# A change to a kernel

A Trainium2 kernel in Tile. Each change is traced through the code before it is run; then its result is given, and at the end why.

## The inputs

From the reference program:

~~~python
D_MODEL = 1024
BATCH = 1
SEQ = 128
DEPTH = 1
DEC_BATCH = 1
DEC_SEQ = 512
PAST_LEN = 128
GRID_W = 64
N_DIR = 2
D_LRU = 1024
LRU_HEADS = 16
LRU_BLOCK = D_LRU // LRU_HEADS
CONV_W = 4
LRU_C = 8.0
D_S5 = 512
S5_GROUP = 16
S5_GROUPS = D_S5 // S5_GROUP
S5_STATE = 64
D_FF = 2816
EPS = 1e-6
kernel_name = "hybrid_rglru_s5_diffusion_step"
~~~

The reference program's inputs, by name, type and shape:

~~~text
x_prompt: float32 [1, 128, 1024]
x_sample: float32 [1, 512, 1024]
c: float32 [1, 1024]
state_lru: float32 [1, 1, 2, 1024]
state_s5_re: float32 [1, 1, 2, 32, 64]
state_s5_im: float32 [1, 1, 2, 32, 64]
c_ctx: float32 [1024]
w_mod: float32 [1, 1024, 6144]
b_mod: float32 [1, 6144]
g_pre_mix: float32 [1, 1024]
g_post_mix: float32 [1, 1024]
g_pre_ffn: float32 [1, 1024]
g_post_ffn: float32 [1, 1024]
w_in: float32 [1, 1024, 2560]
conv_w: float32 [1, 4, 1024]
conv_b: float32 [1, 1024]
lru_w_r: float32 [1, 2, 16, 64, 64]
lru_b_r: float32 [1, 2, 1024]
lru_w_i: float32 [1, 2, 16, 64, 64]
lru_b_i: float32 [1, 2, 1024]
lru_lambda: float32 [1, 2, 1024]
s5_a_re: float32 [1, 2, 32, 64]
s5_a_im: float32 [1, 2, 32, 64]
s5_log_dt: float32 [1, 2, 32]
s5_b_re: float32 [1, 2, 32, 64, 16]
s5_b_im: float32 [1, 2, 32, 64, 16]
s5_c_re: float32 [1, 2, 32, 16, 64]
s5_c_im: float32 [1, 2, 32, 16, 64]
s5_d: float32 [1, 512]
s5_w_glu: float32 [1, 512, 512]
s5_b_glu: float32 [1, 512]
w_proj_lru: float32 [1, 1024, 1024]
w_proj_s5: float32 [1, 512, 1024]
w_gate: float32 [1, 1024, 2048]
b_gate: float32 [1, 2048]
w_out: float32 [1, 1024, 1024]
w_ff_in: float32 [1, 1024, 5632]
w_ff_out: float32 [1, 2816, 1024]
~~~

## The kernel

This version passes the check below. Parts that the changes do not touch are left out, as marked.

~~~python
import math
from collections import deque
from contextlib import ExitStack
import concourse.bass as bass
import concourse.tile as tile
from concourse import mybir
from concourse.masks import make_identity
from concourse._compat import with_exitstack
F32 = mybir.dt.float32
F32R = mybir.dt.float32r
AF = mybir.ActivationFunctionType
ALU = mybir.AluOpType
# ... lines 13 to 16 left out
NP = 128
NS = 512
T = NP + NS
HT = T // 2
TW = 648
TS = T + 2
# ... lines 23 to 33 left out
def hybrid_step_kernel(ctx: ExitStack, tc: tile.TileContext, A, y_prompt, y_sample, o_lru, o_re, o_im):
    nc = tc.nc
    PE, ACT, DVE, POOL, SP = nc.tensor, nc.scalar, nc.vector, nc.gpsimd, nc.sync
    ctx.enter_context(tc.manual_schedule())
    cp = ctx.enter_context(tc.tile_pool(name="const", bufs=1, side="left"))
    wp = ctx.enter_context(tc.tile_pool(name="weights", bufs=3, side="left"))
    hp = ctx.enter_context(tc.tile_pool(name="hn", bufs=2, side="left"))
    tp = ctx.enter_context(tc.tile_pool(name="tok", bufs=20, side="left"))
    psm = tc.tile_pool(name="ps", bufs=4, space=PSUM)
    ps = psm.__enter__()
    dp = ctx.enter_context(tc.tile_pool(name="dram", bufs=1, space=DRAM))
    def tt(out, a, b, op, eng=None):
        (eng or DVE).tensor_tensor(out=out, in0=a, in1=b, op=op)
    def act(out, in_, func, **kw):
        ACT.activation(out=out, in_=in_, func=func, **kw)
# ... lines 49 to 51 left out
        return ps.tile([128, 1024], F32, tag="q", name=name)
    def ttile(name, shape=(128, TW), dt=F32, pool=None):
        return (pool or tp).tile(list(shape), dt, tag="t", name=name)
# ... lines 55 to 75 left out
    POOL.memset(halfpi, math.pi / 2)
# ... lines 77 to 81 left out
    def keep_busy(n, src=None):
        q = psq("busy")
        src = ident if src is None else src
# ... lines 85 to 88 left out
    def unit(src, shape, split=True):
        units.append({"src": src, "shape": list(shape), "split": split})
        return len(units) - 1
    def fetch_to(n):
        while state["fetched"] < min(n, state["cap"]):
            u = units[state["fetched"]]
            pool, tag, bufs = u.get("rawpool", (wp, "raw", 4))
            u["raw"] = pool.tile(u["shape"], F32, tag=tag, bufs=bufs, name="raw")
            SP.dma_start(out=u["raw"], in_=u["src"])
            state["fetched"] += 1
    def split_next(eng=None, lo_eng=None, late=None):
        while state["split"] < len(units):
            i = state["split"]
            u = units[i]
            state["split"] += 1
            if not u["split"]:
                continue
            fetch_to(i + 1)
            pool, bufs = u.get("pool", (wp, 3))
            u["hi"] = pool.tile(u["shape"], F32R, tag="wh", bufs=bufs, name="wh")
            u["lo"] = pool.tile(u["shape"], F32R, tag="wl", bufs=bufs, name="wl")
            if eng is None:
                act(u["hi"], u["raw"], AF.Copy)
            else:
                eng.tensor_copy(out=u["hi"], in_=u["raw"])
            if late is None:
                tt(u["lo"], u["raw"], u["hi"], ALU.subtract, lo_eng)
            else:
                late.append(lambda: tt(u["lo"], u["raw"], u["hi"], ALU.subtract))
            fetch_to(i + 5)
            return True
        return False
    def use(i, ahead=2, eng=None):
        while True:
            done = [j for j in range(state["split"], len(units)) if units[j]["split"]]
            nxt = done[0] if done else len(units)
            n_ahead = sum(units[j]["split"] for j in range(i + 1, nxt))
            if nxt > i and (n_ahead >= ahead or not done):
                break
            split_next(eng)
        return units[i]["hi"], units[i]["lo"]
    def split_act(hi, lo, src, hi_eng="act", lo_eng=None):
        if hi_eng == "act":
            act(hi, src, AF.Copy)
        else:
            hi_eng.tensor_copy(out=hi, in_=src)
        tt(lo, src, hi, ALU.subtract, lo_eng)
    def mtile(q, w, x, ks, first=True, last=True, halves=(0, 1), ht=HT):
        n = len(ks)
        for a, k in enumerate(ks):
            wh, wl = w[a]
            xh, xl = x[k]
            for b, (ww, xx) in enumerate(((wh, xh), (wh, xl), (wl, xh))):
                for h in halves:
                    e = xx.shape[-1] if h else ht
                    mm(q[:, 512 - ht + h * ht:512 - ht + e], ww, xx[:, h * ht:e],
                       first and a == 0 and b == 0, last and a == n - 1 and b == 2)
    def wblocks(i, n=KD, c0=0, ahead=2, eng=None):
        hi, lo = use(i, ahead, eng)
        return [(hi[:, k, c0:c0 + 128], lo[:, k, c0:c0 + 128]) for k in range(n)]
    def colmajor(w, c0, n=128):
        return w[:, c0:c0 + n].rearrange("(k p) c -> p k c", p=128)
    w_in, w_gate, w_mod = A["w_in"][0], A["w_gate"][0], A["w_mod"][0]
    w_plru, w_ps5, w_out = A["w_proj_lru"][0], A["w_proj_s5"][0], A["w_out"][0]
    w_ffi, w_ffo, w_glu = A["w_ff_in"][0], A["w_ff_out"][0], A["s5_w_glu"][0]
    U_XS = [unit(colmajor(w_in, 2048 + m * 128), (128, KD, 128)) for m in range(4)]
    U_G, U_MOD = [], {1: [], 2: []}
    def mod_units(g, k):
        for a in range(2):
            c0 = g * 2048 + a * 1024
            U_MOD[g].append(unit(w_mod[k * 128:(k + 1) * 128, c0:c0 + 1024], (128, 1024), split=False))
    GO = [m for m in range(16) if m != 7] + [7]
    for m in range(15):
        U_G.append(unit(colmajor(w_gate, GO[m] * 128), (128, KD, 128)))
        if 6 <= m < 14:
            mod_units(1, m - 6)
    U_XA, U_GA = [], []
    U_GLU = None
    for c in range(0, 8, 2):
        for j in range(2):
            U_XA.append(unit(colmajor(w_in, (c + j) * 128), (128, KD, 128)))
        for j in range(2):
            U_GA.append(unit(colmajor(w_in, 1024 + (c + j) * 128), (128, KD, 128)))
            if c + j == 1:
# ... lines 173 to 186 stand in the diff
            U_PL[part, m] = unit(colmajor(w_plru, m * 128), (128, KD, 128))
        elif part == "a":
            U_PL[part, m] = unit(w_plru[0:KP * 128, m * 128:(m + 1) * 128].rearrange("(k p) c -> p k c", p=128),
                                 (128, KP, 128))
        else:
            U_PL[part, m] = unit(w_plru[KP * 128:, 0:NP1 * 128].rearrange("(k p) c -> p k c", p=128),
                                 (128, KD - KP, NP1 * 128))
    U_FI = []
    for m in range(KFF):
        U_FI.append([unit(colmajor(w_ffi, c), (128, KD, 128), split=m < 3) for c in (m * 128, DFF + m * 128)])
    U_FO = [[unit(w_ffo[b * 256:(b + 1) * 256, h * 512:(h + 1) * 512].rearrange("(k p) c -> p k c", p=128),
                  (128, 2, 512)) for b in range(KFF // 2)] for h in range(2)]
    s5p = tc.tile_pool(name="s5", bufs=1, side="right")
    s5 = s5p.__enter__()
    stp = tc.tile_pool(name="start", bufs=1, side="right")
    st = stp.__enter__()
    crow = ttile("crow")[0:16, 0:128]
    SP.dma_start(out=crow[0:8], in_=A["c_ctx"].rearrange("(k p) -> k p", p=128))
    SP.dma_start(out=crow[8:16], in_=A["c"][0].rearrange("(k p) -> k p", p=128))
    lr = st.tile([64, N5], F32, name="lr")
    li = st.tile([64, N5], F32, name="li")
    ldt = st.tile([64, 1], F32, name="ldt")
    ACT.dma_start(out=ldt, in_=A["s5_log_dt"][0].rearrange("d (g o) -> (d g) o", o=1))
    ACT.dma_start(out=lr, in_=A["s5_a_re"][0].rearrange("d g p -> (d g) p"))
    ACT.dma_start(out=li, in_=A["s5_a_im"][0].rearrange("d g p -> (d g) p"))
    def htile(name, dt, n):
        return hp.tile([128, KD * TS], dt, tag="H", name=name)[:, 0:n]
    xall = htile("xall", F32, 5 * D).rearrange("p (i c) -> p i c", i=5)
    ball = htile("ball", F32, 5 * D)
    br = ball[0:64, 0:3072].rearrange("p (a b) -> p a b", a=3)
    for i in range(5):
        SP.dma_start(out=xall[:, i], in_=A["x_prompt"][0] if i == 0 else A["x_sample"][0, (i - 1) * 128:i * 128, :])
    def b_load():
        for i, nm in enumerate(("s5_b_re", "s5_b_im", "s5_b_re")):
            ACT.dma_start(out=br[:, i, :], in_=A[nm][0].rearrange("d g p h -> (d g) (p h)"))
    rows = ttile("rows")
    vrow, h0row, srow, brow = rows[:, 0:128], rows[0:64, 128:256], rows[0:16, 256:384], rows[0:56, 384:512]
    POOL.dma_start(out=brow[0:48], in_=A["b_mod"][0].rearrange("(k p) -> k p", p=128))
    POOL.dma_start(out=brow[48:56], in_=A["g_pre_mix"][0].rearrange("(k p) -> k p", p=128))
    VOFF = {}
    off = 0
    DVE.memset(vrow, 0.0)
    for name, n in (("g_pre_ffn", 8), ("conv_w", 32), ("conv_b", 8), ("s5_d", 4),
                    ("s5_b_glu", 4), ("b_gate", 16), ("lru_b_r", 16), ("lru_b_i", 16), ("lru_lambda", 16)):
        src = A[name][0]
        if len(src.shape) == 2:
            src = src.rearrange("a (k p) -> (a k) p", p=128)
        else:
            src = src.rearrange("(k p) -> k p", p=128)
        POOL.dma_start(out=vrow[off:off + n], in_=src)
        VOFF[name] = off
        off += n
    POOL.dma_start(out=srow, in_=A["state_lru"][0, 0].rearrange("d (k p) -> (d k) p", p=128))
    POOL.dma_start(out=h0row[0:32], in_=A["state_s5_re"][0, 0].rearrange("d (g a) p -> (d g) (a p)", a=2))
    POOL.dma_start(out=h0row[32:64], in_=A["state_s5_im"][0, 0].rearrange("d (g a) p -> (d g) (a p)", a=2))
    wm, wmg = {}, []
    def wm_load(a, k, tag):
        if tag == "gp1":
            if not wmg:
                wmg.append(s5.tile([128, 4, 1024], F32, tag="gp1", name="wmg"))
            t = wmg[0][:, k % 4]
        else:
            t = wp.tile([128, 1024], F32, tag=tag, bufs=4 if tag == "raw" else 3, name="wm")
        SP.dma_start(out=t, in_=w_mod[k * 128:(k + 1) * 128, a * 1024:(a + 1) * 1024])
        wm[a, k] = t
    for k, tag in enumerate(("raw", "raw", "wh", "wl", "wh", "wl", "wh", "wl")):
        wm_load(1, k, tag)
    fetch_to(2)
    cst = cp.tile([128, KD, 32], F32, name="cst")
    DVE.memset(cst, 0.0)
    ct_ = ttile("ctanh")[0:16, 0:128]
    act(ct_, crow, AF.Tanh, scale=0.5)
    DVE.scalar_tensor_tensor(out=ct_, in0=ct_, scalar=1.0, in1=crow, op0=ALU.add, op1=ALU.mult)
    q = psq("q_c")
    transpose(q[:, 0:16], ct_)
    DVE.tensor_scalar(out=cst[:, :, 0:2], in0=q[:, 0:16].rearrange("p (s k) -> p k s", s=2), scalar1=0.5,
                      scalar2=None, op0=ALU.mult)
    dt = st.tile([64, 1], F32, name="dt")
    act(dt, ldt, AF.Exp)
    rr = st.tile([64, 12, N5], F32, name="rr")
# ... lines 267 to 275 left out
    def b_layout(i):
# ... lines 277 to 280 left out
        late_b.append(lambda d: act(B2[i][d], qv[:, d], AF.Copy) if i else DVE.tensor_copy(out=B2[i][d], in_=qv[:, d]))
# ... lines 282 to 351 left out
    POOL.memset(BB[:, 64], 0.0)
# ... lines 353 to 355 left out
        Gt.append(s5.tile([128, 2, 16, 8, H5], F32, tag=f"gp{d}", name=f"Gt{d}"))
# ... lines 357 to 396 left out
        bg.append((1.2, lambda d=d: bn_make(d)))
        bg.append((2.1, lambda d=d: cmul(d, gslot(d, 0), bn[d], FST[:, 0, 64:96], FX)))
# ... lines 399 to 422 left out
    def mod0_done(a, q, fill=None):
        row = ttile("mrow")[:, 0:256]
        act(row, q[:, 0:256], AF.Copy)
# ... lines 426 to 436 left out
    def mod_step(g, k, w):
        if k == 0:
            mq[g] = psq("q_m")
        for j in range(4):
            mm(mq[g][32 * j:32 * j + 32, 0:512], cst[:, k, :],
               w[j // 2][:, (j % 2) * 512:(j % 2) * 512 + 512], k == 0, k == KD - 1)
# ... lines 443 to 453 left out
    def mod_row(g):
        row = ttile("mrow")[:, 0:512]
        act(row, mq[g][:, 0:512], AF.Copy)
        return row
    def mod_done(g, pre=None, row=None):
        row = mod_row(g) if row is None else row
# ... lines 460 to 472 left out
    def mod_raw(g, k):
        fetch_to(U_MOD[g][2 * k + 1] + 1)
        return [units[U_MOD[g][2 * k + a]]["raw"] for a in range(2)]
    def vec_columns():
# ... lines 477 to 481 left out
        act(V, q[:, 0:128], AF.Copy)
        act(h0, q[:, 128:144], AF.Copy)
        act(bmt, q[:, 144:200], AF.Copy)
        act(s0, q[:, 512:576].rearrange("p (a b) -> p a b", a=2), AF.Copy)
# ... lines 486 to 494 left out
    for k in range(KD + 1):
        if k < KD:
# ... lines 497 to 500 left out
            if k in (4, 6):
                DVE.tensor_copy(out=t[:, 0:T], in_=q[:, 0:T])
            else:
                act(t[:, 0:T], q[:, 0:T], AF.Copy)
# ... lines 505 to 514 left out
    split_next(late=late)
# ... lines 516 to 535 left out
    def hn_make(k):
        t = xnT[k]
        seg = ((0, NP), (NP, T))
        for s, (a, b) in enumerate(seg):
            act(hnh[:, k, a:b], t[:, a:b], AF.Copy, scale=sc[:, 0, k, s:s + 1])
# ... lines 541 to 546 left out
    split_next()
# ... lines 548 to 581 left out
    def c_tables():
        for i, dst in enumerate((P0, Q0)):
            q = psq("q_cc")
            for o in range(8):
                transpose(q[:, o * 128:(o + 1) * 128], cr[:, o, i:i + 2, :])
            dv = dst.rearrange("p g h -> p (g h)")
            if i == 0:
                act(dv[0:64], q[0:64], AF.Copy)
                act(dv[64:128], q[64:128], AF.Copy, scale=-1.0)
            else:
                act(dv, q, AF.Copy)
    Ud = dp.tile([G5, H5, 8, NCH], F32, name="Ud")
    U = [ttile(f"U{i}") for i in range(4)]
    def Ug(g):
        return U[g // 8][:, (g % 8) * NCH:(g % 8 + 1) * NCH]
    def shift(q, bias=None, eng=None):
        b = cp.tile([128, 2], F32, tag="shift", bufs=2, name="shift")
        if eng is DVE:
            DVE.tensor_copy(out=b, in_=q[:, 832:834])
        elif bias is None:
            act(b, q[:, 832:834], AF.Copy)
        else:
            act(b, q[:, 832:834], AF.Identity, bias=bias)
        return b
    def seg_act(out, q, func, b):
        for s, (lo_, hi_) in enumerate(((0, NP), (NP, T))):
            act(out[:, lo_:hi_], q[:, 192 + lo_:192 + hi_], func, bias=b[:, s:s + 1])
    def xs_out(m, q):
        xu = ttile("xu")
        v = xu.rearrange("p (j c) -> p j c", c=NCH)
        DVE.memset(v[:, :, 16:17], 0.0)
        b = shift(q)
        act(v[:, :, 0:16], q[:, 192:320].rearrange("p (c j) -> p j c", j=8), AF.Identity, bias=b[:, 0:1])
        DVE.tensor_scalar(out=v[:, :, 17:81], in0=q[:, 320:832].rearrange("p (j c) -> p j c", j=8),
                          scalar1=b[:, 1:2], scalar2=None, op0=ALU.add)
        SP.dma_start(out=Ud[8 * m:8 * m + 8].rearrange("g h j c -> (g h) (j c)"), in_=xu)
    def u_load(m):
        for j in range(8):
            SP.dma_start(out=U[m][16 * j:16 * j + 16].rearrange("h (g c) -> h g c", c=NCH),
                         in_=Ud[8 * m:8 * m + 8, :, j, :].rearrange("g h c -> h g c"))
    xq = [psq(f"q_xs{m}") for m in range(2)]
    qm = psq("q_m")
    for k in range(KD):
        for m in range(2):
            w = [(units[U_XS[m]]["hi"][:, k], units[U_XS[m]]["lo"][:, k])]
            mtile(xq[m], w, hn, [k], first=k == 0, last=k == KD - 1, halves=(0,))
        mod0_step(0, k, qm)
        if k == 3:
            w2 = wblocks(U_XS[2], ahead=0)
            bg_run(5.4)
    mod0_done(0, qm)
    for i, nm in enumerate(("s5_c_re", "s5_c_im", "s5_c_re")):
        SP.dma_start(out=cr[:, :, i, :], in_=A[nm][0].rearrange("d (o g) h p -> (g h) (d o) p", g=8))
    shv = mod0[:, 0]
    DVE.tensor_copy(out=hnh[:, :, T:TS], in_=shv)
    tt(hnl[:, :, T:TS], shv, hnh[:, :, T:TS], ALU.subtract)
    xq.append(psq("q_xs2"))
    mtile(xq[2], w2, hn, range(KD), halves=(0,))
    softplus_exp()
    bg_run(4)
    for m in range(2):
        mtile(xq[m], wblocks(U_XS[m], ahead=0), hn, range(KD), halves=(1,))
        if m == 0:
            split_next()
        bg_run(2.4 + 1.0 * m)
        if m:
            u_load(m - 1)
        xs_out(m, xq[m])
    mtile(xq[2], w2, hn, range(KD), halves=(1,))
    w = wblocks(U_XS[3])
    bg_run(2.4)
    u_load(1)
    xs_out(2, xq[2])
    q = psq("q_xs")
    mtile(q, w, hn, range(KD))
    bg_run(6.6)
    u_load(2)
    xs_out(3, q)
    c_tables()
    stp.__exit__(None, None, None)
    fp = tc.tile_pool(name="scan", bufs=1, side="right")
# ... lines 663 to 671 stand in the diff
            ACT.dma_start(out=gd[GO[m]], in_=g[:, 0:T])
        return g[:, 0:T]
    def state_stage(d):
        bmt = {}
        def prep(p):
            q = psq("q_bt")
            for e in range(2):
                for ri in range(2):
                    transpose(q[:, (e * 2 + ri) * 128:(e * 2 + ri + 1) * 128],
                              Gt[d][:, ri, 2 * p + e].rearrange("p j h -> p (j h)"))
            b = ttile("bmt")
            act(b[:, 0:512], q[:, 0:512], AF.Copy)
            bmt[p] = b
        prep(0)
        yield
        prep(1)
        for lo_, n in ((0, 6), (6, 6), (12, 4)):
            q = psq("q_s")
            for gp in range(lo_, lo_ + n):
                p, e = divmod(gp, 2)
                for ri in range(2):
                    for a in range(2):
                        o = (e * 2 + ri) * 128 + a * 64
                        c = ri * 512 + (gp - lo_) * NCH
                        mm(q[64 * a:64 * a + 64, c:c + NCH], bmt[p][:, o:o + 64], Ug(2 * gp + a), True, True)
                if e and p < 6:
                    prep(p + 2)
            bg_run(2.6 if n == 6 else 1.6)
            src = q.rearrange("p (r c) -> p r c", r=2)[:, :, 0:n * NCH].rearrange("p r (g c) -> p r g c", c=NCH)
            dst = F[:, :, 16 * d + lo_:16 * d + lo_ + n]
            if d == 0:
                DVE.tensor_copy(out=dst[:, 0, :, 1:82], in_=src[:, 0])
                act(dst[:, 1, :, 1:82], src[:, 1], AF.Copy)
            else:
                for r in range(2):
                    for a, b, o in ((0, 16, 1), (17, 81, 18)):
                        dv, sv = dst[:, r, :, o:o + b - a], src[:, r, :, a:b][:, :, ::-1]
                        if r == 0:
                            DVE.tensor_copy(out=dv, in_=sv)
                        else:
                            act(dv, sv, AF.Copy)
        yield
    def scan_setup():
        DVE.memset(F[:, :, :, 0:1], 0.0)
        DVE.tensor_copy(out=F[:, :, :, 17], in_=s0)
    t1 = fpool.tile([128, 2, 32, 2], F32, name="sc1")
    t2 = fpool.tile([128, 2, 32, 2], F32, name="sc2")
    def scan_step(c):
        if c < 16:
            Hc, Hn = F[:, :, :, c::17][:, :, :, 0:2], F[:, :, :, c + 1::17][:, :, :, 0:2]
            n = 2
        else:
            Hc, Hn = F[:, :, :, 17 + c:18 + c], F[:, :, :, 18 + c:19 + c]
            n = 1
        if n == 1:
            t = t1.rearrange("p a g c -> p (a g c)").rearrange("p (a b g) -> p a b g", a=2, b=2)
            h, o = Hc[:, :, :, 0], Hn[:, :, :, 0]
            tt(t, h.unsqueeze(1).to_broadcast([128, 2, 2, 32]), MX, ALU.mult)
            tt(o, o, t[:, :, 0], ALU.add)
            tt(o, o, t[:, :, 1], ALU.add)
            return
        a, b = t1[:, :, :, 0:n], t2[:, :, :, 0:n]
        re = PR[:, 8, 64:96].unsqueeze(1).unsqueeze(3).to_broadcast([128, 2, 32, n])
        im = AX[:, 1].unsqueeze(3).to_broadcast([128, 2, 32, n])
        tt(a, Hc, re, ALU.mult)
        tt(b, Hc[:, ::-1], im, ALU.mult)
        tt(Hn, Hn, a, ALU.add)
        tt(Hn, Hn, b, ALU.add)
    def p_step(d, k, ab):
        a, b = [t[:, 0:512].rearrange("p (g h) -> p g h", h=H5) for t in ab]
        s = slice(32 * d, 32 * d + 32)
        tt(a, P0[:, s], PR[:, k, s].unsqueeze(2).to_broadcast([128, 32, H5]), ALU.mult)
        tt(b, Q0[:, s], PI[:, k, s].unsqueeze(2).to_broadcast([128, 32, H5]), ALU.mult)
        tt(Pt[d][:, :, k - 1 if d else 8 - k, :], a, b, ALU.subtract)
    Kd = dp.tile([G5, 32, 15 * H5], F32, name="Kd")
    dmask = s5.tile([128, 8, H5], F32, name="dmask")
    dcol = s5.tile([128, 8], F32, name="dcol")
    def k_setup():
        POOL.memset(dcol, 0.0)
        for j in range(4):
            POOL.dma_start(out=dcol[32 * j:32 * j + 16],
                           in_=A["s5_d"][0].rearrange("(q j h o) -> j h q o", q=8, j=4, o=1)[j])
        for j in range(4):
            tt(dmask[32 * j:32 * j + 32],
               ident[32 * j:32 * j + 32, 32 * j:32 * j + 16].unsqueeze(1).to_broadcast([32, 8, H5]),
               dcol[32 * j:32 * j + 32].unsqueeze(2).to_broadcast([32, 8, H5]), ALU.mult, POOL)
    def k_stage(qi):
# ... lines 759 to 770 left out
        act(kt, q[:, 0:240], AF.Copy)
# ... lines 772 to 783 left out
        Pt.append(s5.tile([128, 32, 8, H5], F32, tag=f"gp{d}", name=f"Pt{d}"))
# ... lines 785 to 787 left out
    gate_job(0)
# ... lines 789 to 792 left out
    next(sg0)
    bg_run(1.0)
    next(sg0)
    p_start(0)
    for k in range(1, 9):
        bg.append((2.1, lambda k=k: p_step(0, k, pab)))
    for d in range(2):
        bg.append((2.1, lambda d=d: bb_make(d)))
    for m in range(1, 3):
        gate_job(m)
        bg_run(GB)
    bg_run(upto="G1")
    next(sg1)
    gate_job(3)
    bg_run(GB)
    next(sg1)
# ... lines 809 to 812 left out
        bg.append((2.1, lambda k=k: p_step(1, k, pab)))
# ... lines 814 to 816 left out
    for m in range(4, 14):
        gate_job(m)
# ... lines 819 to 821 left out
        if m < 12:
            mod_step(1, m - 4, mod_raw(1, m - 4))
# ... lines 824 to 833 left out
    def y_states(ct):
        Hst = []
        for d in range(2):
# ... lines 837 to 839 left out
            for ri in range(2):
                for a in range(2):
                    for (o, n, p0) in (((0, 81, 0),) if d == 0 else ((0, 16, 0), (17, 64, 17))):
# ... lines 843 to 846 left out
                        if (ri + a) % 2:
                            act(dv, sv, AF.Copy)
                        else:
                            DVE.tensor_copy(out=dv, in_=sv)
            if d:
                POOL.memset(hv[:, :, :, 16:17], 0.0)
            Hst.append(h)
        return Hst
    def y_mm(ct, tks, Hst):
        ysb = [ttile(f"ysb{a}") for a in range(2)]
        for half in range(2):
# ... lines 858 to 867 left out
            for a in range(2):
                src = q[0:NCH, 0:512].rearrange("p (g j h) -> p j g h", g=4, j=8)[:, ::-1][:, 4 * a:4 * a + 4]
                dst = ysb[a][0:NCH, 0:512].rearrange("p (j g h) -> p j g h", j=4, g=8)[:, :, 4 * half:4 * half + 4]
                if a:
                    act(dst, src, AF.Copy)
# ... lines 873 to 875 left out
    def y_out(ct, ysb):
# ... lines 877 to 883 left out
        act(v[:, NP:T].rearrange("p (a j c) -> p a j c", a=2, j=4), qv[:, :, :, 17:81], AF.Gelu_apprx_tanh)
# ... lines 885 to 901 left out
    def lru_x(c, q):
        x = ttile("xap", pool=lps[-1])
        POOL.memset(x[:, 0:2], 0.0)
        POOL.memset(x[:, 130:133], 0.0)
        POOL.memset(x[:, 645:648], 0.0)
# ... lines 907 to 918 left out
    def lru_ul(c):
# ... lines 920 to 922 left out
        act(uh, u, AF.Copy)
        tt(ul, u, uh, ALU.subtract)
        fr[c] += (uh, ul)
    def lru_w(c):
        wh = ttile("lwh", dt=F32R, pool=lp)[:, 0:512].rearrange("p (a c) -> p a c", a=4)
        wl = ttile("lwl", dt=F32R, pool=lp)[:, 0:512].rearrange("p (a c) -> p a c", a=4)
        act(wh, lw[c % 2], AF.Copy)
# ... lines 930 to 937 left out
    def lru_gelu(c, q):
        g = ttile("gel")[:, 0:T]
        seg_act(g, q, AF.Gelu_apprx_tanh, shift(q))
        gel[c] = g
    def lru_raw(c, q):
        g = ttile("gel")[:, 0:T]
# ... lines 944 to 947 left out
        u, uh, ul, wh, wl = fr[c]
# ... lines 949 to 960 left out
    def lru_iu(c):
        u = fr.pop(c)[0]
        for d in range(2):
            tt(bk[c][d, 1], bk[c][d, 1], u, ALU.mult)
    def lru_decay(cs, between=None, then=None):
        ta = {}
        for c in cs:
            for d in range(2):
                ta[c, d] = ttile("ta", pool=lp)[:, 0:644]
                act(ta[c, d], bk[c][d, 0], AF.Tanh, scale=sp[:, 0, d * 8 + c:d * 8 + c + 1])
        if between:
            between()
        for c in cs:
            for d in range(2):
                act(bk[c][d, 0], bk[c][d, 0], AF.Exp, scale=sp[:, 1, d * 8 + c:d * 8 + c + 1])
        if then:
            then()
        for c in cs:
            for d in range(2):
                t = ta[c, d]
                act(t, t, AF.Sqrt)
        return ta
    def lru_drive(ta, cs):
        for c in cs:
            for d in range(2):
                t = ta[c, d]
                DVE.scalar_tensor_tensor(out=t, in0=bk[c][d, 0], scalar=1.0, in1=t, op0=ALU.add, op1=ALU.mult)
                tt(bk[c][d, 1], bk[c][d, 1], t, ALU.mult)
    def lru_scan(c):
        r = bk.pop(c)
# ... lines 991 to 1000 left out
        hf, hb = h[0][:, 0:T], h[1][:, 0:T]
        tt(hf, hf, hb, ALU.add)
        bk[c] = hf
    def lru_mul(c):
        tt(bk[c], bk[c], gel.pop(c), ALU.mult)
    def lru_split(c):
        hf = bk.pop(c)
        yh = ttile(f"yah{c}", dt=F32R, pool=lp)[:, 0:T]
        yl = ttile(f"yal{c}", dt=F32R, pool=lp)[:, 0:T]
        act(yh, hf, AF.Copy)
        tt(yl, hf, yh, ALU.subtract)
        ya.append((yh, yl))
        dump(f"ya{c}", hf)
# ... lines 1014 to 1016 left out
    gate_job(14)
# ... lines 1018 to 1028 left out
            hst = y_states(ct + 1)
        xq = lru_xa(ct) if ct < 2 else lru_ga(ct - 2)
        y_out(ct, ysb)
        if ct < 2:
            xs0.append(lru_x(ct, xq))
        else:
            lru_gelu(ct - 2, xq)
    fp.__exit__(None, None, None)
    s5p.__exit__(None, None, None)
    lpool = tc.tile_pool(name="lru", bufs=27, side="right")
    lp = lpool.__enter__()
    lps.append(lp)
    for i in range(2):
        lw.append(lp.tile([128, 4, 128], F32, tag=f"lw{i}", bufs=1, name=f"lw{i}"))
        DVE.memset(lw[i], 0.0)
        lw_fetch(i)
    for ct in range(4):
        v = vs[ct]
        vh = ttile(f"vsh{ct}", dt=F32R, pool=lp)[:, 0:T]
        vl = ttile(f"vsl{ct}", dt=F32R, pool=lp)[:, 0:T]
        DVE.tensor_copy(out=vh, in_=v[:, 0:T])
        tt(vl, v[:, 0:T], vh, ALU.subtract)
        vsh.append((vh, vl))
    yf, ys = [], []
    def glu_job(m):
        q = psq("q_glu")
        mtile(q, wblocks(U_GLU[m // 2], 4, (m % 2) * 128), vsh, range(4))
        g = ttile("sg")[:, 0:T]
        act(g, q[:, 192:832], AF.Sigmoid, bias=vec("s5_b_glu", m))
        tt(g, g, vs[m][:, 0:T], ALU.mult)
        yf.append(g)
        dump(f"ys{m}", g)
    for m in range(4):
        glu_job(m)
        if m % 2:
            lru_conv(m // 2, xs0[m // 2])
            lru_ul(m // 2)
    softplus()
    for c in range(2):
        lru_w(c)
    for c in range(2, 8, 2):
        q = lru_xa(c)
        if c > 2:
            lru_scan(c - 4)
        xs = [lru_x(c, q)]
        q = lru_xa(c + 1)
        if c > 2:
            lru_scan(c - 3)
            lru_mul(c - 4)
            lru_mul(c - 3)
        lru_conv(c, xs[0])
        xs.append(lru_x(c + 1, q))
        lru_gates(c - 2)
        lru_gates(c - 1)
        lru_conv(c + 1, xs[1])
        gq = [lru_ga(c)]
        def front():
            lru_iu(c - 2)
            lru_iu(c - 1)
            for j in range(2):
                lru_ul(c + j)
            for j in range(2):
                lru_w(c + j)
            gq.append(lru_ga(c + 1, ahead=1))
        def s5_split():
            for m, g in enumerate(yf):
                yh = ttile(f"ysh{m}", dt=F32R)[:, 0:T]
                yl = ttile(f"ysl{m}", dt=F32R)[:, 0:T]
                act(yh, g, AF.Copy)
                tt(yl, g, yh, ALU.subtract)
                ys.append((yh, yl))
            split_next()
        if c < 6:
            ta = lru_decay((c - 2, c - 1), front, split_next)
        else:
            ta = lru_decay((c - 2, c - 1), None, lambda: [front(), s5_split()])
        lru_drive(ta, (c - 2, c - 1))
        if c > 2:
            lru_split(c - 4)
            lru_split(c - 3)
# ... lines 1109 to 1116 stand in the diff
    mp = []
# ... lines 1118 to 1126 stand in the diff
        w = [(hi[:, k - k0, c0:c0 + 128], lo[:, k - k0, c0:c0 + 128]) for k in ks]
        mtile(q, w, ya, ks, first, last)
    pl1 = []
    def pl_first(m):
        q = psq("q_pl")
        pl_mm(q, "a", m, range(KP))
# ... lines 1133 to 1157 stand in the diff
    lru_drive(ta, (6, 7))
    for c in (6, 7):
# ... lines 1160 to 1175 stand in the diff
    mt = {}
    def mix_add(m):
        tt(mp[m], pt[m], mp[m], ALU.add, POOL)
        dump(f"m{m}", mp[m])
    def mix_split(m):
        if m == 7:
            mix_add(m)
        mh = ttile(f"mh{m}", dt=F32R)[:, 0:T]
        ml = ttile(f"ml{m}", dt=F32R)[:, 0:T]
        act(mh, mp[m], AF.Copy)
        tt(ml, mp[m], mh, ALU.subtract)
        mt[m] = (mh, ml)
# ... lines 1188 to 1196 stand in the diff
                for i in range(NP1):
                    q = psq("q_pl")
                    pl_mm(q, "b", i, range(KP, KD))
                    tt(plp[:, i], q[:, 192:832], plp[:, i], ALU.add)
# ... lines 1201 to 1206 stand in the diff
                pt[m] = gts[:, m] if m < 7 else ttile("t7")[:, 0:T]
# ... lines 1208 to 1214 stand in the diff
            transpose(q[0:16, 0:128], nl.rearrange("p d k -> p (d k)"))
            nlo = ttile("nlo", pool=lp)
            DVE.tensor_copy(out=nlo[0:16, 0:128], in_=q[0:16, 0:128])
# ... lines 1218 to 1224 stand in the diff
    wo = wop.__enter__()
    for k in range(3, 8):
        units[U_WO[k]]["pool"] = (wo, 5)
    for k in range(6, 8):
        units[U_WO[k]]["rawpool"] = (wo, "x1", 2)
    G1 = [wo.tile([128, D], F32, tag=f"G1{s}", bufs=1, name=f"G1{s}") for s in range(2)]
    x1d = dp.tile([5, 128, D], F32, name="x1d")
    hn2h = htile("hn2h", F32R, KD * T).rearrange("p (k t) -> p k t", k=KD)
    hn2l = htile("hn2l", F32R, KD * T).rearrange("p (k t) -> p k t", k=KD)
    st2 = cp.tile([128, 5, 4], F32, name="st2")
    xr = {}
    def x_load(i):
        t = wo.tile([128, D], F32, tag="xr", bufs=2, name="xr")
        src = A["x_prompt"][0] if i == 0 else A["x_sample"][0, (i - 1) * 128:i * 128, :]
        SP.dma_start(out=t, in_=src)
        xr[i] = t
    def rstd(o, eng_sum):
        DVE.tensor_scalar(out=o, in0=eng_sum, scalar1=1.0 / D, scalar2=EPS, op0=ALU.mult, op1=ALU.add)
        DVE.reciprocal(out=o, in_=o)
        act(o, o, AF.Sqrt)
    xn2 = {}
    def wo_mm(i, mid):
        q = psq("q_wo")
        tok = slice(128 * i, 128 * i + 128)
        for k in range(KD):
            if k in mid:
                mid[k]()
            if i == 0:
                use(U_WO[k], min(3, 7 - k))
            wh, wl = use(U_WO[k], 0)
            mh, ml = mt[k]
            for b, (xx, ww) in enumerate(((mh, wh), (ml, wh), (mh, wl))):
                for h in range(2):
                    mm(q[:, h * 512:(h + 1) * 512], xx[:, tok], ww[:, h * 512:(h + 1) * 512],
                       k == 0 and b == 0, k == KD - 1 and b == 2)
        return q
    def wo_evac(i, q):
        s = min(i, 1)
        x1 = wo.tile([128, D], F32, tag="x1", bufs=2, name="x1")
        act(x1, q, AF.Square, accum_out=st2[:, i, 0:1])
        rstd(st2[:, i, 1:2], st2[:, i, 0:1])
        DVE.scalar_tensor_tensor(out=x1, in0=q, scalar=st2[:, i, 1:2], in1=G1[s], op0=ALU.mult, op1=ALU.mult)
        tt(x1, x1, xr.pop(i), ALU.add)
        SP.dma_start(out=x1d[i], in_=x1)
        dump(f"x1_{i}", x1)
        w = wo.tile([128, D], F32, tag="xw", bufs=2, name="xw")
        act(w, x1, AF.Square, accum_out=st2[:, i, 2:3])
        rstd(st2[:, i, 3:4], st2[:, i, 2:3])
        DVE.tensor_scalar(out=w, in0=x1, scalar1=st2[:, i, 3:4], scalar2=None, op0=ALU.mult)
        xn2[i] = w
    def hn2_tile(i):
        s = min(i, 1)
        tok = slice(128 * i, 128 * i + 128)
        w = xn2.pop(i)
        q = psq("q_x2")
        for k in range(KD):
            transpose(q[:, k * 128:(k + 1) * 128], w[:, k * 128:(k + 1) * 128])
        w3 = w.rearrange("p (k t) -> p k t", k=KD)
        for k in range(KD):
            DVE.tensor_scalar(out=w3[:, k], in0=q[:, k * 128:(k + 1) * 128], scalar1=sc[:, 1, k, s:s + 1],
                              scalar2=sh[:, 1, k, s:s + 1], op0=ALU.mult, op1=ALU.add)
        for a in range(2):
            ks = slice(4 * a, 4 * a + 4)
            act(hn2h[:, ks, tok], w3[:, ks], AF.Copy)
            tt(hn2l[:, ks, tok], w3[:, ks], hn2h[:, ks, tok], ALU.subtract)
    for i in range(5):
        mid = {7: lambda: hn2_tile(i - 1)} if i else {3: lambda: mix_split(7)}
        if i == 4:
            mid[3] = lambda: [split_next(lo_eng=(DVE, POOL, POOL)[j]) for j in range(3)]
        q = wo_mm(i, mid)
        if i == 4:
            f = [ttile(f"f{k}") for k in range(KD)]
            for k in range(KD):
                tt(f[k][:, 0:512], hn2h[:, k, 0:512], hn2l[:, k, 0:512], ALU.add, POOL)
        if i == 0:
            for s in range(2):
                SP.dma_start(out=G1[s], in_=gsc[0, s:s + 1, :].to_broadcast([128, D]))
            x_load(0)
            x_load(1)
        elif i < 4:
# ... lines 1305 to 1323 left out
    def ff_act(m):
        s = ttile("sl")[:, 0:T]
        a, b = [ffq.pop(j)[:, 128:768] if j < 3 else ffq.pop(j)[:, 192:832] for j in (2 * m, 2 * m + 1)]
# ... lines 1327 to 1339 left out
    lo_t, hi_t = slice(0, HT), slice(HT, T)
# ... lines 1341 to 1345 left out
    def sums(m):
# ... lines 1347 to 1349 left out
        tt(s12[:, 0], rb[:, 0:KH], rb[:, KH:KD], ALU.add, POOL)
        tt(s12[:, 1], s12[:, 0], ra[:, 0:KH], ALU.subtract, POOL)
        tt(s34[:, 0], ra[:, 0:KH], rb[:, 0:KH], ALU.subtract, POOL)
        tt(s34[:, 1], ra[:, KH:KD], s12[:, 1], ALU.subtract, POOL)
        return ra, s12, s34, rb[:, KH:KD]
    def wsplit(src, small=False):
# ... lines 1356 to 1358 left out
        act(hi, src, AF.Copy)
# ... lines 1360 to 1365 left out
    for k in range(KD):
        tt(f[k][:, 512:T], hn2h[:, k, 512:T], hn2l[:, k, 512:T], ALU.add)
    tk = [[ttile("tk")[:, 0:T].rearrange("p (j t) -> p j t", j=2) for j in range(2)] for k in range(KH)]
    for k in range(KH):
# ... lines 1370 to 1373 left out
        tt(b[:, 0], q[:, hi_t], p[:, hi_t], ALU.subtract, POOL)
    for k in range(KH):
        tt(tk[k][1][:, 1], f[k + KH][:, lo_t], tk[k][0][:, 1], ALU.subtract, POOL)
    ff_mm(0, (1,))
    split_next()
    for k in range(KH):
        act(Th[:, 0:2, k], tk[k][0], AF.Copy)
# ... lines 1381 to 1383 left out
    split_next()
    ff_mm(2, (1,))
    def t3_split():
        for k in range(KH):
            act(Th[:, 2, k], tk[k][1][:, 0], AF.Copy)
            tt(Tl[:, 2, k], tk[k][1][:, 0], Th[:, 2, k], ALU.subtract)
    def t4_split():
        for k in range(KH):
            act(hn2h[:, k, hi_t], tk[k][1][:, 1], AF.Copy)
            tt(hn2l[:, k, hi_t], tk[k][1][:, 1], hn2h[:, k, hi_t], ALU.subtract)
    ff_mm(3)
    split_next()
# ... lines 1396 to 1413 left out
    def act_split(m, pool):
        s = acts[m]
        hi, lo = [ttile(f"a{n}{m}", (128, TW if pool is tp else T), F32R, pool)[:, 0:T] for n in "hl"]
        act(hi, s, AF.Copy)
        tt(lo, s, hi, ALU.subtract)
        acts[m] = (hi, lo)
    for m in range(3, KFF):
# ... lines 1421 to 1423 left out
        s = (ttile(f"act{m}") if m < NTP else ttile(f"act{m}", (128, T), pool=fpool))[:, 0:T]
        prod(X, x1[0], B11)
        act(m1, X[:, 0:HT], AF.Copy)
# ... lines 1427 to 1431 left out
        act(m5, Y[:, 0:HT], AF.Copy)
        prod(X, x2[1], T2, False)
        act(u2, X[:, 0:HT], AF.Copy)
# ... lines 1435 to 1438 left out
        else:
            split_next()
        prod(X, x3[0], T3, False)
        act(u3, X[:, 0:HT], AF.Copy)
        if more:
            y2 = wsplit(sm[1])
        else:
            split_next()
        prod(Y, x3[1], B22, False)
        tt(s[:, hi_t], Y[:, 0:HT], u2, ALU.add)
        tt(u3, u3, m5, ALU.add, POOL)
# ... lines 1450 to 1452 left out
        else:
            split_next()
# ... lines 1455 to 1473 left out
        wh, wl = w
# ... lines 1475 to 1515 left out
    for i in (0, 4, 2, 1, 3):
# ... lines 1517 to 1533 left out
        else:
            DVE.scalar_tensor_tensor(out=o0, in0=f0[i], scalar=r, in1=o0, op0=ALU.mult, op1=ALU.add)
            tt(o1, t, o1, ALU.add, POOL)
# ... lines 1537 to 1561 left out
~~~

## The check

Each version is built for the chip and then run in the instruction-level simulator with its race detector on. The run must end, and the outputs must be finite and agree with the reference within bounds. A version can fail by a data race, a semaphore race, a deadlock, NaN or inf, wrong values, a read of memory that it has not written, or a refusal by the build. The simulator fills memory that was never written with NaN and refuses most reads of bytes that still belong to an earlier tile. Tile gives a tile its slot at its first write; tiles of one tag take their slots in the order in which the code first writes them, while other ready work may be reordered; a deadlock over slots is found when the kernel is built.

## Change 1, to the kernel above

~~~diff
--- before.py
+++ after.py
@@ -173,14 +173,17 @@
                 U_GLU = [unit(w_glu[:, m * 256:m * 256 + 256].rearrange("(k p) c -> p k c", p=128), (128, 4, 256))
                          for m in range(2)]
     U_G.append(unit(colmajor(w_gate, GO[15] * 128), (128, KD, 128)))
-    U_PS = [unit(w_ps5[:, m * 256:m * 256 + 256].rearrange("(k p) c -> p k c", p=128), (128, 4, 256))
-            for m in range(4)]
+    U_PS = []
+    for m in range(4):
+        if m == 3:
+            mod_units(2, 0)
+        U_PS.append(unit(w_ps5[:, m * 256:m * 256 + 256].rearrange("(k p) c -> p k c", p=128), (128, 4, 256)))
     NP1, KP = 3, 6
     U_PL, U_WO = {}, []
     items = [("a", m) for m in range(NP1)] + [("f", NP1), ("b", 0)] + [("f", m) for m in range(NP1 + 1, 8)]
     for j, (part, m) in enumerate(items + [("o", k) for k in range(8)]):
-        if 2 <= j < 10:
-            mod_units(2, j - 2)
+        if j in (1, 2, 3, 4, 6, 7, 8):
+            mod_units(2, len(U_MOD[2]) // 2)
         if part == "o":
             U_WO.append(unit(w_out[m * 128:(m + 1) * 128, :], (128, 1024)))
         elif part == "f":
@@ -663,9 +666,12 @@
     fpool = fp.__enter__()
     F = fpool.tile([128, 2, 32, 82], F32, name="F")
     gd = dp.tile([16, 128, T], F32, name="gd")
-    def gate_job(m, pool=None):
+    def gate_mm(m):
         q = psq("q_g")
         mtile(q, wblocks(U_G[m]), hn, range(KD))
+        return q
+    def gate_job(m, pool=None, q=None):
+        q = gate_mm(m) if q is None else q
         g = ttile("gate", pool=pool)
         seg_act(g, q, AF.Sigmoid, shift(q, vec("b_gate", GO[m])))
         if pool is None:
@@ -1109,8 +1115,8 @@
         for j in range(2):
             (lru_gelu if c < 6 else lru_raw)(c + j, gq[j])
         warm(AF.Sigmoid)
+    gq15 = gate_mm(15)
     gate_t = {}
-    gate_job(15)
     def gate_load(m):
         gate_t[m] = ttile("gld")[:, 0:T]
         POOL.dma_start(out=gate_t[m], in_=gd[m])
@@ -1118,9 +1124,13 @@
     def ps5(m):
         q = psq("q_p5")
         mtile(q, wblocks(U_PS[m // 2], 4, (m % 2) * 128, ahead=0), ys, range(4))
-        t = gate_t.pop(8 + m)
-        tt(t, q[:, 192:832], t, ALU.mult)
-        mp.append(t)
+        mp.append(ttile("mp")[:, 0:T])
+        act(mp[m], q[:, 192:832], AF.Copy)
+        tt(mp[m], mp[m], plp[:, NP1 + m] if m < 8 - NP1 else gate_t.pop(8 + m), ALU.mult, POOL)
+    steps = iter(range(8))
+    def step():
+        k = next(steps)
+        mod_step(2, k, mod_raw(2, k))
     def pl_mm(q, part, m, ks, first=True, last=True):
         hi, lo = use(U_PL[part, 0 if part == "b" else m], 0)
         c0, k0 = (m * 128, KP) if part == "b" else (0, 0)
@@ -1133,25 +1143,31 @@
         act(plp[:, m], q[:, 192:832], AF.Copy)
     split_next()
     lru_gates(6)
+    gate_job(15, q=gq15)
     lru_gates(7)
-    for m in range(8, 14):
-        gate_load(m)
     lru_scan(4)
     lru_scan(5)
     lru_mul(4)
     lru_mul(5)
     plp = htile("plp", F32, KD * T).rearrange("p (m t) -> p m t", m=8)
     gts = htile("gts", F32, KD * T).rearrange("p (m t) -> p m t", m=8)
+    for m in range(8 - NP1):
+        POOL.dma_start(out=plp[:, NP1 + m], in_=gd[8 + m])
+    gate_load(13)
+    gate_load(14)
     for m in range(8):
-        POOL.dma_start(out=gts[:, m], in_=gd[m])
+        ACT.dma_start(out=gts[:, m], in_=gd[m])
     split_next()
-    ps5(0)
     lru_iu(6)
     lru_iu(7)
-    gate_load(14)
-    gate_load(15)
-    ps5(1)
-    ta = lru_decay((6, 7), None, lambda: [lru_split(4), lru_split(5)])
+    def front():
+        split_next()
+        ps5(0)
+        ps5(1)
+        lru_split(4)
+        lru_split(5)
+    ta = lru_decay((6, 7), None, front)
+    step()
     ps5(2)
     split_next()
     ps5(3)
@@ -1160,16 +1176,18 @@
         act(gel[c], gel[c], AF.Gelu_apprx_tanh)
     ps5(4)
     split_next()
+    step()
     ps5(5)
+    gate_load(15)
     lru_scan(6)
+    ps5(6)
     split_next()
-    ps5(6)
+    ps5(7)
     lru_scan(7)
-    ps5(7)
     lru_mul(6)
     lru_mul(7)
+    step()
     split_next()
-    mod_step(2, 0, mod_raw(2, 0))
     pl_first(0)
     lru_split(6)
     lru_split(7)
@@ -1188,9 +1206,9 @@
     pt = {}
     for j, (part, m) in enumerate(items):
         if j:
+            if part in "af" and j < 7:
+                step()
             split_next()
-            if j < 8:
-                mod_step(2, j, mod_raw(2, j))
             if part == "a":
                 pl_first(m)
             elif part == "b":
@@ -1201,6 +1219,7 @@
                     tt(plp[:, i], plp[:, i], gts[:, i], ALU.mult)
                     pt[i] = plp[:, i]
                     mix_add(i)
+                mix_split(NP1)
             else:
                 q = psq("q_pl")
                 pl_mm(q, "f", m, range(KD))
@@ -1208,7 +1227,7 @@
                 tt(pt[m], q[:, 192:832], gts[:, m], ALU.mult)
                 if m < 7:
                     mix_add(m)
-                for i in {NP1 + 1: (NP1,), NP1 + 2: (0, 1), NP1 + 3: (2, 4), NP1 + 4: (5,)}.get(m, ()):
+                for i in {NP1 + 1: (0, 1), NP1 + 2: (2, 4), NP1 + 3: (5,), NP1 + 4: (6,)}.get(m, ()):
                     mix_split(i)
         if j == 2:
             q = psq("q_nl")
@@ -1218,7 +1237,6 @@
             SP.dma_start(out=o_lru[0, 0].rearrange("d (k p) -> (d k) p", p=128), in_=nlo[0:16, 0:128])
         if j == 3:
             pre2 = mod_pre(2)
-    mix_split(6)
     fetch_to(state["split"] + 4)
     lpool.__exit__(None, None, None)
     wop = tc.tile_pool(name="wo", bufs=5, side="right")
~~~

### Trace

1. Hunks in order.
 - Unit list: `mod_units(2, 0)` moves before `U_PS[3]`, and the other seven pairs go at j in (1,2,3,4,6,7,8). This touches the order of the `raw` ring (4 slots).
 - `gate_mm` is split out of `gate_job`; it touches PSUM tag `q`.
 - `gq15 = gate_mm(15)` comes early, and its evacuation is moved between `lru_gates(6)` and `lru_gates(7)`.
 - `ps5` evacuates by ACT into a new tok tile `mp`, then multiplies on POOL with `plp[:, NP1 + m]` or a gate tile. `step` iterates the mod steps.
 - `plp[:, 3..7]` is loaded from `gd[8..12]`, `gts` loads move to the ACT queue, and `front()` carries a `split_next()`, two `ps5` and two `lru_split`.
 - `step()` and `ps5` are interleaved differently; `gate_load(15)` is moved.
 - The item loop steps only when `part in "af" and j < 7`; `mix_split` calls are shifted.

2. Mod units. `items` is a0, a1, a2, f3, b0, f4, f5, f6, f7: nine entries, j = 0..8. The pair inserted before PS3 is k=0. At j = 1,2,3,4,6,7,8 the value `len(U_MOD[2]) // 2` is 1..7. All eight pairs exist, and the indices `2*k + a` agree with the append order.

3. Step calls. Are there eight? Three stand before the loop (after `lru_decay`, after `ps5(4)`, after `lru_mul(7)`). In the loop j = 1, 2 (a), 3 (f), 5, 6 (f) step, while j=4 is "b". That is five more, eight in all, so `iter(range(8))` is exactly consumed and `k == KD - 1` is reached.

4. New operands of `ps5`. ACT reads PSUM `q[:, 192:832]` and writes SBUF; POOL then multiplies SBUF by SBUF. The Trainium skill's PSUM page forbids GpSimd only PSUM operands, and neither POOL operand is in PSUM. For m = 0..4 the factor is `plp[:, 3..7]`, written by the POOL DMA from `gd[8..12]`. For m = 5, 6, 7 it is `gate_t` 13, 14, 15; 13 and 14 are loaded before `front`, and 15 after `ps5(5)` but before `ps5(7)`. GO[15] is 7, so which gate lands in `gd[15]` depends on `GO`: m=7 has GO=8, and the DRAM row is `gd[GO[m]]`. Job 14 writes row 15 and job 15 writes row 7; row 7 is read into `gts[:, 7]` after `gate_job(15, q=gq15)`. The sources are all written earlier in the code.

5. `plp` overwrite. `pl_first(m)` writes `plp[:, 0..2]`, and the gates sit in 3..7, so these do not collide.

6. Split counts, the `wh`/`wl` rings. `split_next` takes `u.get("pool", (wp, 3))`, so three slots per tag. The starting point is `wblocks(U_G[15])` with `ahead=2`: `use` loops until `n_ahead >= 2`, so PS0 and PS1 are split when the matmuls of G15 are written. Every later `use` here has ahead 0 and finds its unit already split.
 Before the change the explicit calls are: before `lru_gates(6)` PS2; before `ps5(0)` PS3; after `ps5(2)` a0; after `ps5(4)` a1; before `ps5(6)` a2; before `pl_first(0)` f3. The loop, j = 1..8, gives b0, f4, f5, f6, f7, o0, o1, o2. It ends with exactly o0..o2 in `wp`, which matches `for k in range(3, 8): units[U_WO[k]]["pool"] = (wo, 5)`.

7. The same count after the change. The call before `lru_iu(6)` stays as context, and `front()` adds one; no `split_next()` is removed in any hunk. The sequence is PS2, PS3, a0 (in `front`), a1 (after `ps5(2)`), a2 (after `ps5(4)`), f3 (after `ps5(6)`), b0 (before `pl_first(0)`). The loop then gives f4, f5, f6, f7, o0, o1, o2, o3. At j = 8 unit `U_WO[3]` is split while its `pool` entry is still unset, so it goes into `wp`. Setting `"pool"` afterwards has no effect, since `state["split"]` has passed it.

8. Is that harmful? In `wp` with 3 slots the order is o0, o1, o2, o3, so o3 takes the slot of o0. The first write is `act(u["hi"], u["raw"], AF.Copy)`, and it waits until o0 is released. The readers of o0 are the k=0 matmuls of `wo_mm(i, mid)` for i = 0..4, since `wh, wl = use(U_WO[k], 0)` is taken anew for each i.
 `wo_mm(0)` needs o3 at k=3, so its `q` cannot finish until o3 is written. `wo_mm(4)` at k=0 reads o0 and needs a fifth `q_wo` tile.
 Could reordering save it? Each `q` is [128, 1024] F32, 4 KiB per partition, and PSUM has 16 KiB per partition (the Trainium skill's page on PSUM), so at most four exist. The fifth needs one of `wo_mm(0..3)` evacuated, and each of these accumulates over k=3 with o3. So o3 waits on o0's release, that on `wo_mm(4)`, that on an evacuation, and that on o3. The cycle closes under any order.

9. An earlier place with the same shape. a0 in `front` takes the slot of PS1 (PS0, PS1, PS2 fill the ring, PS3 takes PS0's). PS1 is read by `ps5(2)` and `ps5(3)`, later in the code. The ACT copies of `ps5(0)` and `ps5(1)` stand behind that write on ACT. `ps5(0)`, `ps5(1)`, `mq[2]` from `step()` and `ps5(2)` would hold four `q` tiles, and `ps5(3)` needs a fifth while the ACT evacuations are blocked. If ACT keeps code order this already stops; if ready work may overtake, it may clear. The same pressure returns for a1 over PS2 before `ps5(4)`, `ps5(5)`.

10. `raw` ring and other places. Fetches ahead of mod pairs wait on `mod_step` matmuls, and those matmuls depend on loaded data, `cst` and the `q` tile `mq[2]`. `mix_split(6)` is now run at m=7 after `mix_add(6)`, so it reads written data. No fault found here that precedes the cycle.

11. Weighing. Values, operands and unit indices hold, and the added `split_next()` shifts the whole split sequence by one. That puts o3 in a three-slot ring whose oldest tile is needed until the last output block, a circular wait on every schedule, with an earlier possible stop in `front`. The forecast is a deadlock over slots, found at the build.

Verdict before the run: it deadlocks (chance of passing: 5 in 100).

### Result

The version deadlocked.

~~~text
DeadlockException: Deadlock detected!
Tile q_p5_4960 (needed by I-4961, InstMatmult from kernel.py::50) is waiting for a slot of tag 'q' of pool 'ps' (bufs=4); all of that tag's slots are held by q_m_4917, q_p5_4849, q_p5_4877, q_p5_4922.
Tile raw_4847 (needed by I-4848, InstDMACopy from kernel.py::97) is waiting for a slot of tag 'raw' (without tag= or offset=, a tile's tag is its name) of pool 'weights' (bufs=4); all of that tag's slots are held by raw_4698, raw_4821, raw_4823, raw_4825.
Tile wh_4843 (needed by I-4845, InstActivation from kernel.py::48) is waiting for a slot of tag 'wh' (without tag= or offset=, a tile's tag is its name) of pool 'weights' (bufs=3); all of that tag's slots are held by wh_4640, wh_4694, wh_4817.
If the tiles on a line above must be live at the same time, raise bufs= for their tag or give some of them another tag.
  line 1576, in kernel: with tile.TileContext(nc) as tc:
~~~

## Trying a fix

Step 9 found it: `wh_4843` is a0's split in `front`, waiting for PS1 (`wh_4640`); `q_p5_4960` is `ps5(3)`, and `q_m_4917` with three `q_p5` tiles fills `q`. Dropping the `split_next()` before `lru_iu(6)` makes the one in `front` PS3's, curing step 7's o3 too.

~~~diff
--- before.py
+++ after.py
@@ -1158,5 +1158,4 @@
     for m in range(8):
         ACT.dma_start(out=gts[:, m], in_=gd[m])
-    split_next()
     lru_iu(6)
     lru_iu(7)
~~~

PS3 in `front` waits only for the matmuls of `ps5(0)` and `ps5(1)`, which need two `q` tiles; a0 then waits for `ps5(3)` with `ps5(0..2)` already evacuated ahead of it on ACT. Later splits wait at most for the next matmul group, and the loop ends at o2 in `wp`. At the b0 group `q_m` and three `q_pl` tiles fill `q` exactly. The remaining risk is the 20 tok slots, now carrying `mp`, partly in left-out lines. Chance of passing: 82 in 100.

The patched version passed the check.

The run confirms that dropping the `split_next()` before `lru_iu(6)` is enough for the build and the check; it was not run on a chip. The patch cures the fault and keeps the change's `front()`. It gives up the earlier PS3 split, with the fetches that it starts, and needs no other place mended. "Later splits wait at most for the next matmul group" is loose for f6, which waits for all three b0 groups. That the 20 tok slots suffice rested partly on left-out lines; the run bears it out.

## Why change 1 failed

The rule comes from the code and the message: a tile of a full tag gets its slot only when every reader of an older tile is done, and under `tc.manual_schedule()`, as here, work written behind its first write on that engine waits too.

In the kernel before the change `tt(t, q[:, 192:832], t, ALU.mult)` emptied `q` on DVE. That alone was no escape, since `split_next` also puts the `lo` subtract on DVE and it reads the ACT copy. But a0 was split only after `ps5(2)`, so the evacuations of `ps5(0..2)` stood ahead of it and `ps5(3)` found a slot. `mq[2]` was not yet open either, but the place of the split is enough: in the patched version `mq[2]` is open at that point and the build passes.

On a chip. The build stops while the instructions are being ordered, so no program exists and nothing reaches a chip.

The trace in hindsight. Step 9 holds the reported cycle. It hedged: "if ready work may overtake, it may clear"; the build stopped on it.

Steps 8 and 11 decided on another cause, o3 in the three-slot ring. The recount stands: the failing code has one more `split_next()` than the kernel before, so its loop would end at o3 in `wp`. That cycle was not run, since the build stopped first. The patched version has one call fewer and ends at o2, so it lacks both faults, and its pass does not test the second one alone. Ranking o3 as the main finding, with step 9 as "an earlier possible stop", was the wrong order.

To carry over. When PSUM evacuations are queued behind a weight split on the same engine, take the last job that reads the tile being replaced, and count the PSUM tiles of the tag that must be live when it runs: its own, those whose evacuation waits behind the split, and any accumulator left open, such as `mq[2]`. Where `tc.manual_schedule()` fixes that engine's order, as here, that count must not exceed the tag's `bufs`. Here it is `ps5(0..3)` and `mq[2]`, five tiles for four slots. Also recount the `split_next()` calls when one is added.
